# A change to a kernel

A Trainium2 kernel in raw Bass. Each change is traced through the code before it is run; then its result is given, and at the end why.

## The inputs

From the reference program:

~~~python
D_MODEL = 2048
BATCH = 1
SEQ = 256
DEPTH = 2
CHUNK = 64
N_EVEN = (DEPTH + 1) // 2
N_ODD = DEPTH // 2
A_HEADS = 8
A_DK = 128
A_DV = 128
A_WIDTH = A_HEADS * A_DV
B_GROUPS = 8
B_GROUP_DIM = 128
B_WIDTH = B_GROUPS * B_GROUP_DIM
SGU_BLOCK = 128
AB_IN = 4 * A_WIDTH + 2 * B_WIDTH
AB_MIX = A_WIDTH + B_WIDTH
C_HEADS = 32
C_KV_HEADS = 4
C_GROUP = C_HEADS // C_KV_HEADS
HEAD_DIM = 64
WINDOW = 128
WINDOW_CHUNKS = WINDOW // CHUNK
KW = WINDOW_CHUNKS * CHUNK
QKV_DIM = (C_HEADS + 2 * C_KV_HEADS) * HEAD_DIM
ATTN_SCALE = HEAD_DIM ** -0.5
NUM_BUCKETS = 32
MAX_DISTANCE = 128
D_FF = -(-8 * D_MODEL // (3 * 256)) * 256
EPS = 1e-6
kernel_name = "hybrid_hgrn2_sgu_swa_sink_trunk"
_drawn_inputs = setup_inputs
def setup_inputs(seed: int = 0) -> dict:
    key = jax.random.key(seed)
    ks = jax.random.split(key, 17)
    f32 = jnp.float32
    nrm = lambda k, shape, s: jax.random.normal(k, shape, f32) * s
    return {
        "x": nrm(ks[0], (BATCH, SEQ, D_MODEL), 1.0),
        "mix_norm": 1.0 + nrm(ks[1], (DEPTH, D_MODEL), 0.02),
        "ffn_norm": 1.0 + nrm(ks[2], (DEPTH, D_MODEL), 0.02),
        "final_norm": 1.0 + nrm(ks[3], (D_MODEL,), 0.02),
        "w_ab_in": nrm(ks[4], (N_EVEN, D_MODEL, AB_IN), D_MODEL ** -0.5),
        "a_lb_raw": nrm(ks[5], (N_EVEN, A_HEADS * A_DK), 1.0),
        "a_out_norm": 1.0 + nrm(ks[6], (N_EVEN, A_WIDTH), 0.02),
        "b_v_norm": 1.0 + nrm(ks[7], (N_EVEN, B_WIDTH), 0.02),
        "b_spatial_w": nrm(ks[8], (N_EVEN, B_GROUPS, SGU_BLOCK, SGU_BLOCK), SGU_BLOCK ** -0.5),
        "b_spatial_b": 1.0 + nrm(ks[9], (N_EVEN, B_GROUPS, SGU_BLOCK), 0.1),
        "w_ab_out": nrm(ks[10], (N_EVEN, AB_MIX, D_MODEL), AB_MIX ** -0.5),
        "w_qkv": nrm(ks[11], (N_ODD, D_MODEL, QKV_DIM), D_MODEL ** -0.5),
        "c_sinks": nrm(ks[12], (N_ODD, C_HEADS), 0.5),
        "w_c_out": nrm(ks[13], (N_ODD, C_HEADS * HEAD_DIM, D_MODEL), (C_HEADS * HEAD_DIM) ** -0.5),
        "rel_bias": nrm(ks[14], (NUM_BUCKETS, C_HEADS), 0.5),
        "w_ffn_in": nrm(ks[15], (DEPTH, D_MODEL, 2 * D_FF), D_MODEL ** -0.5),
        "w_ffn_out": nrm(ks[16], (DEPTH, D_FF, D_MODEL), D_FF ** -0.5),
    }
def setup_inputs(seed=0):
    import zlib
    import numpy as np
    out = dict(_drawn_inputs(seed))
    spreads = {}
    factors = {'mix_norm': 2.891,
     'ffn_norm': 8.621,
     'final_norm': 25.416,
     'a_out_norm': 18.354,
     'b_v_norm': 22.985,
     'c_sinks': 179.03,
     'b_spatial_b': 3.789,
     'rel_bias': 8.0}
    for name, (base, spread) in spreads.items():
        noise = np.random.default_rng([zlib.crc32(name.encode()), seed]).standard_normal(out[name].shape)
        drawn = base * np.exp(spread * noise) if base else spread * noise
        out[name] = __import__('jax').numpy.asarray(drawn.astype(out[name].dtype))
    for name, factor in factors.items():
        out[name] = (out[name] * factor).astype(out[name].dtype)
    return out
~~~

## The kernel

This version passes the check below. Parts that the changes do not touch are left out, as marked.

~~~python
from contextlib import ExitStack
import concourse.bass as bass
import numpy as np
from concourse import mybir
F32 = mybir.dt.float32
F32R = mybir.dt.float32r
I32 = mybir.dt.int32
ALU = mybir.AluOpType
ACT = mybir.ActivationFunctionType
AX = mybir.AxisListType
P = 128
D = 2048
T = 256
NT = T // P
KT = D // P
W = 512
GROUPS = D // W
HEADS = 8
CHUNK = 64
D_FF = 5632
FB = D_FF // W
# ... lines 22 to 32 left out
EPS = 1e-6
# ... lines 34 to 38 left out
R_ABO = R_AB + AB_ROUNDS
R_F0 = R_ABO + GROUPS
# ... lines 41 to 44 left out
R_F1 = R_CO + GROUPS
AB_COLS = [1024, 1536, 0, 512, 2048, 2560, 5120, 5632, 4096, 4608, 3072, 3584]
F_R, Q_R, I_R, V_R, U_R, GATE_R = range(0, 12, 2)
# ... lines 48 to 51 left out
def shape_constants():
    s = np.arange(P)[:, None]
    t = np.arange(P)[None, :]
    mats = [s == t, (s <= t) & (s // CHUNK == t // CHUNK)]
    mats += [(s // (2 * b) == t // (2 * b)) & (s // b % 2 == 0) & (t // b % 2 == 1) for b in LEVELS]
    rel = np.arange(3 * CHUNK - 1) - (2 * CHUNK - 1)
    n = np.abs(rel)
    far = np.log(np.maximum(n, 1).astype(np.float32) / np.float32(8)) / np.float32(np.log(16.0)) * np.float32(8)
# ... lines 60 to 68 stand in the diff
        def sb(name, shape, dt=F32, at=None):
            size = -(-4 * int(np.prod(shape[1:])) // 32) * 32
            if at is None:
                at = place[0]
                place[0] += size
            return nc.alloc_sbuf_tensor_at(name, shape, dt, offset=at)
        def sem(name):
            return ctx.enter_context(nc.semaphore(name))
        raw = sb("raw", [P, RAWS, 2 * W])
        w_hi = sb("w_hi", [P, RING, 2 * W], F32R)
        w_lo = sb("w_lo", [P, RING, 2 * W], F32R)
        x = sb("x", [P, NT, D])
        xT_hi = sb("xT_hi", [P, KT, T], F32R)
# ... lines 82 to 88 stand in the diff
        rms = sb("rms", [P, 5, NT])
        rstd = sb("rstd", [P, 5, NT])
        o_sum = sb("o_sum", [P, NT, HEADS])
        o_rstd = sb("o_rstd", [P, NT, HEADS])
        v_sum = sb("v_sum", [P, NT, 1])
# ... lines 94 to 96 left out
        far = sb("far", [P, 2, HEADS])
# ... lines 98 to 107 left out
        bvn = sb("bvn", [P, 1024], at=bias_at)
        KB = 1024
        at_mix = scratch
        E = sb("E", [P, NT, 1024], at=at_mix)
        G = sb("G", [P, NT, 1024], at=at_mix + 8 * KB)
        kT = sb("kT", [P, NT, 1024], at=at_mix + 16 * KB)
        qT = sb("qT", [P, NT, 1024], at=at_mix + 24 * KB)
        mixT_hi = sb("mixT_hi", [P, KT, T], F32R, at=at_mix)
        mixT_lo = sb("mixT_lo", [P, KT, T], F32R, at=at_mix + 16 * KB)
        r1 = at_mix + 32 * KB
        lf = sb("lf", [P, NT, 1024], at=r1)
        kk = sb("kk", [P, NT, 1024], at=r1 + 8 * KB)
        att = sb("att", [P, 3, 1024], at=r1)
        swT = sb("swT", [P, HEADS, P], at=bias_at + 4 * KB)
        v_a = sb("v_a", [P, NT, 1024], at=r1 + 12 * KB)
        f_raw = sb("f_raw", [P, NT, 1024], at=r1 + 16 * KB)
        q_tok = sb("q_tok", [P, NT, 1024], at=r1 + 20 * KB)
        v_b = sb("v_b", [P, NT, 1024], at=r1 + 20 * KB)
        mixB_hi = sb("mixB_hi", [P, HEADS, T], F32R, at=bias_at)
        mixB_lo = sb("mixB_lo", [P, HEADS, T], F32R, at=r1 + 20 * KB)
# ... lines 128 to 134 stand in the diff
        hT_lo = sb("hT_lo", [P, 4, T], F32R, at=at_mix + 8 * KB)
        fnorm = sb("fnorm", [P, D], at=at_mix + 12 * KB)
        q_c = sb("q_c", [P, 2, NT, W], at=r1)
        qT_c = sb("qT_c", [P, 2, 4, 4, CHUNK], at=r1 + 8 * KB)
        k_c = sb("k_c", [P, NT, C_KV, 2, HD], at=r1 + 16 * KB)
        kT_c = sb("kT_c", [P, C_KV, T], at=r1 + 20 * KB)
        v_c = sb("v_c", [P, 3, C_KV * HD], at=r1 + 24 * KB)
        probs = sb("probs", [P, 4, 4, P], at=r1 + 28 * KB)
        pT = sb("pT", [P, 4, 4, P], at=r1 + 36 * KB)
        assert end <= nc.sbuf_usable_end, (end, nc.sbuf_usable_end)
        rel_dram = nc.dram_tensor("rel_dram", [C_HEADS, CHUNK, 192], F32, kind="Internal").ap()
        ps = ctx.enter_context(nc.psum_tensor("ps", [P, 8, W], F32))
        PAIR = [ps[:, 2 * i:2 * i + 2, :] for i in range(4)]
        SIDE = [PAIR[2], PAIR[3]]
        flat = [pair.rearrange("p b n -> p (b n)") for pair in PAIR]
        side = flat[2:]
        ident = consts[:, C_IDENT, :]
# ... lines 152 to 163 stand in the diff
        xT_ready = sem("xT_ready")
        squares = sem("squares")
        mean_ready, root_ready, rstd_ready = sem("mean_ready"), sem("root_ready"), sem("rstd_ready")
        ab_read = sem("ab_read")
        f_chain = sem("f_chain")
        f_step, lf_ready = sem("f_step"), sem("lf_ready")
        kdiff_ready, k_ready = sem("kdiff_ready"), sem("k_ready")
        item_done = sem("item_done")
        side_free = [sem("side_a_free"), sem("side_b_free")]
        att_clear = sem("att_clear")
        e_ready, exp_done, scaled = sem("e_ready"), sem("exp_done"), sem("scaled")
        v_squares, v_mean, v_root, v_normed = sem("v_squares"), sem("v_mean"), sem("v_root"), sem("v_normed")
        v_rs = sem("v_rs")
# ... lines 177 to 183 stand in the diff
        v_mid_in, sink_ready = sem("v_mid_in"), sem("sink_ready")
        c_done = sem("c_done")
        kT_ready, qTc_ready = sem("kT_ready"), sem("qTc_ready")
        logit_ready, top_step, top_ready = sem("logit_ready"), sem("top_step"), sem("top_ready")
        exp_ready, sinke_ready, den_step, probs_ready = (
            sem("exp_ready"), sem("sinke_ready"), sem("den_step"), sem("probs_ready"))
        pT_ready, ch_ready, cT_ready = sem("pT_ready"), sem("ch_ready"), sem("cT_ready")
        fnorm_in, weighted, y_ready, y1_ready, stored = (
            sem(n) for n in ("fnorm_in", "weighted", "y_ready", "y1_ready", "stored"))
        block = ctx.enter_context(nc.Block())
        @block.sync
        def _(sp):
            ab_w = w_ab_in[0].rearrange("(k p) n -> p k n", p=P)
            abo_w = w_ab_out[0].rearrange("(k p) n -> p k n", p=P)
            qkv_w = w_qkv[0].rearrange("(k p) n -> p k n", p=P)
            co_w = w_c_out[0].rearrange("(k p) n -> p k n", p=P)
            def load(r, s, view, k0, col):
                if not (isinstance(r, int) and r == 0 and s < RAWS):
                    sp.wait_ge(lo_ready, r * RING + (s + 1 - RAWS))
                sp.dma_start(raw[:, s % RAWS, :].rearrange("p (k n) -> p k n", k=2),
                             view[:, bass.ds(k0, 2), bass.ds(col, W)]).then_inc(landed[s % RAWS], 16)
            def load_round(r, view, col, first=0):
                for s in range(first, RING):
                    load(r, s, view, 2 * s, col)
            def load_output(base, view, order):
                for c, (n, k0) in enumerate(order):
                    load(base + c // RING, c % RING, view, k0, n * W)
# ... lines 211 to 218 stand in the diff
            load(0, 3, ab_w, 6, AB_COLS[0])
            load_x(2)
            load_x(3)
            load_round(0, ab_w, AB_COLS[0], first=RAWS)
# ... lines 223 to 225 left out
            def load_ffn(layer, base):
                w1 = w_ffn_in[layer].rearrange("(k p) n -> p k n", p=P)
                w2 = w_ffn_out[layer].rearrange("(k p) n -> p k n", p=P)
                def down(r, f):
                    for s in range(RING):
                        load(r, s, w2, f * 4 + s % 2 * 2, s // 2 * W)
                load_round(base, w1, 0)
                load_round(base + 1, w1, D_FF)
                if layer == 0:
                    sp.wait_ge(rel_out, 16)
                    for j in range(C_KV):
                        for h2 in range(2):
                            for pp in range(2):
                                head = 8 * j + 2 * pp + h2
                                src = bass.AP(tensor=rel_dram.tensor,
                                              offset=rel_dram.offset + head * CHUNK * 192 + CHUNK - 1,
                                              ap=[[191, CHUNK], [4 * CHUNK * 192, 2], [1, P]])
                                sp.dma_start(bias[pp * CHUNK:(pp + 1) * CHUNK, j, h2, :, :], src).then_inc(bias_in, 16)
                with sp.Fori(2, FB + 1) as m:
                    load_round(m * 3 + (base - 4), w1, (m - 1) * W)
                    load_round(m * 3 + (base - 3), w1, m * W + (D_FF - W))
# ... lines 247 to 254 left out
            for g in range(GROUPS):
                sp.wait_ge(y_ready, g + 1)
                sp.wait_ge(y1_ready, g + 1)
                sp.dma_start(ov[:, :, g * W:(g + 1) * W], x[:, :, g * W:(g + 1) * W]).then_inc(stored, 16)
            sp.wait_ge(stored, 16 * GROUPS)
# ... lines 260 to 265 stand in the diff
                act.wait_ge(landed[s % RAWS], r * (16 * RING // RAWS) + 16 * (s // RAWS + 1))
                if not (isinstance(r, int) and r == 0):
                    act.wait_ge(chunk_used, r * RING + (s + 1 - RING))
                act.activation(w_hi[:, s, :], raw[:, s % RAWS, :], ACT.Copy).then_inc(hi_ready, 1)
# ... lines 270 to 273 left out
            def ahead(r, s):
                for c in range(done[0], r * RING + s + 1):
                    hi(c // RING, c % RING)
                    done[0] = c + 1
            def xT_his(phase, g, banks):
                for b in range(2):
                    act.wait_ge(xt_done, 8 * phase + 2 * g + b + 1)
                    for h in range(2):
                        k = 4 * g + 2 * b + h
                        ins = act.mul(xT_hi[:, k, :], banks[:, b, h * T:(h + 1) * T],
                                      cols[:, COLS[phase] + k:COLS[phase] + k + 1])
                    ins.then_inc(xh_ready, 1)
            def square_group(phase, g):
                for t in range(NT):
                    n = 2 * (GROUPS * phase + g) + t
                    if n:
                        act.wait_ge(squares, n)
                    act.activation(junk[:, :], x[:, t, g * W:(g + 1) * W], ACT.Square,
                                   accum_out=ssq[:, phase, t, g:g + 1]).then_inc(squares, 1)
            def root(phase):
# ... lines 294 to 315 stand in the diff
                for t in range(NT):
                    ins = act.activation(dst[:, t, c0:c0 + W], PAIR[r % 2][:, t, :], fn,
                                         scale=rstd[:, 0, t:t + 1])
                ins.then_inc(ab_read, 1)
# ... lines 320 to 322 left out
            reads = {F_R: (ACT.Identity, f_raw), Q_R: (ACT.Silu, q_tok), I_R: (ACT.Identity, v_a),
                     V_R: (ACT.Gelu, v_b), U_R: (ACT.Gelu, u_b), GATE_R: (ACT.Silu, gate)}
            def read(r):
                read_round(r, *reads[r // 2 * 2], r % 2 * W)
            for r in range(1, AB_ROUNDS):
                if r == 5:
                    ahead(5, 1)
                    for t in range(NT):
                        act.wait_ge(item_done, 5 + t)
                        act.copy(qT[:, t, :], side[t]).then_inc(side_free[t], 1)
                ahead(r, 5)
                if r == 1:
                    act.wait_ge(rstd_ready, 1)
                if r - 1 == I_R:
# ... lines 337 to 344 stand in the diff
                    act.dma_start(rel_dram[:, :, 0:191],
                                  relv[:, 0:191].rearrange("h (o r) -> h o r", o=1).broadcast_to([C_HEADS, CHUNK, 191])
                                  ).then_inc(rel_out, 16)
                    act.wait_ge(ab_read, 2)
                    act.wait_ge(ones_set, 1)
# ... lines 350 to 361 left out
                if r == 3:
                    for t in range(NT):
                        act.wait_ge(item_done, t + 1)
                        act.copy(G[:, t, :], side[t]).then_inc(side_free[t], 1)
# ... lines 366 to 368 left out
                if r == V_R + 2:
                    act.wait_ge(ab_read, V_R + 2)
# ... lines 371 to 375 left out
                    act.activation(v_rstd[:, :, :], v_rstd[:, :, :], ACT.Sqrt).then_inc(v_root, 1)
            def turned_his(item, hi_part, k0, scale):
                act.wait_ge(item_done, item + 1)
                for b in range(2):
                    for h in range(2):
                        k = k0 + 2 * b + h
                        ins = act.mul(hi_part[:, k, :], SIDE[item % 2][:, b, h * T:(h + 1) * T], scale(k))
                    ins.then_inc(mh_ready, 1)
            R = R_ABO
            ahead(R, 3)
            turned_his(22, mixB_hi, 0, lambda k: ones[:, 0:1])
            turned_his(23, mixB_hi, 4, lambda k: ones[:, 0:1])
            ahead(R, 5)
            read(11)
            for t in range(NT):
                exp_level(14 + t, t, 128)
            ahead(R, 7)
            act.wait_ge(item_done, 27)
            act.copy(att[:, 2, :], side[0]).then_inc(side_free[0], 1)
# ... lines 395 to 404 stand in the diff
                for n, (r, s) in enumerate(((b + 2, 6), (b + 3, 1), (b + 3, 7), (b + 4, 7))):
                    ahead(r, s)
                    xT_his(phase, n, PAIR[pairs[n]])
                    square_group(phase, n)
# ... lines 409 to 414 left out
            def hT_his(f, layer):
                for b in range(2):
                    act.wait_ge(ht_done, f * 2 + (2 * FB * layer + b + 1))
                    for h in range(2):
                        ins = act.copy(hT_hi[:, 2 * b + h, :], PAIR[1][:, b, h * T:(h + 1) * T])
# ... lines 420 to 446 left out
            def read_kv():
                act.wait_ge(chunk_used, RING * (R_QKV + 1))
                for t in range(NT):
# ... lines 450 to 452 left out
                    ins = act.mul(v_c[:, t, :], PAIR[0][:, t, C_KV * HD:W], rstd[:, 2, t:t + 1])
# ... lines 454 to 470 left out
            def read_pT(j):
                act.wait_ge(c_done, c_item(j, "pT"))
                act.copy(pT[:, 2:4, :, :].rearrange("p n h q -> p (n h q)"), side[1]).then_inc(pT_ready, 1)
# ... lines 474 to 478 left out
            def read_qT(j):
                act.wait_ge(c_done, c_item(j, "qT"))
                act.copy(qT_c[:, j % 2, :, :, :].rearrange("p n k q -> p k n q"),
                         side[1].rearrange("p (k n q) -> p k n q", k=4, n=4)).then_inc(qTc_ready, 1)
# ... lines 483 to 503 left out
            act.dma_start(fnorm[:, :], final_norm.rearrange("(a n) -> a n", a=1).broadcast_to([P, D])).then_inc(fnorm_in, 16)
            ffn(1, R_F1)
            ahead(R_F1 + FFN_ROUNDS - 1, 7)
            for g in range(GROUPS):
# ... lines 508 to 511 left out
            for g in range(GROUPS):
                c = slice(g * W, (g + 1) * W)
# ... lines 514 to 516 left out
        def _(dve):
# ... lines 518 to 524 left out
            def ahead(r, s):
                for c in range(done[0], r * RING + s + 1):
                    lo(c // RING, c % RING)
                    done[0] = c + 1
            def xT_los(phase, g, banks):
                for b in range(2):
                    dve.wait_ge(xh_ready, 8 * phase + 2 * g + b + 1)
                    for h in range(2):
                        k = 4 * g + 2 * b + h
                        ins = dve.scalar_tensor_tensor(
                            out=xT_lo[:, k, :], in0=banks[:, b, h * T:(h + 1) * T],
                            scalar=cols[:, COLS[phase] + k:COLS[phase] + k + 1], in1=xT_hi[:, k, :],
                            op0=ALU.mult, op1=ALU.subtract)
                    ins.then_inc(xT_ready, 1)
            def norm(phase):
                dve.wait_ge(squares, 2 * GROUPS * (phase + 1))
                dve.tensor_reduce(rms[:, phase, :], ssq[:, phase, :, :], AX.X, ALU.add).then_inc(f_chain, 1)
                f_count[0] += 1
                dve.wait_ge(f_chain, f_count[0])
                dve.tensor_scalar(rms[:, phase, :], rms[:, phase, :], 1.0 / D, EPS, ALU.mult, ALU.add).then_inc(mean_ready, 1)
                dve.wait_ge(root_ready, phase + 1)
                dve.reciprocal(rstd[:, phase, :], rms[:, phase, :]).then_inc(rstd_ready, 1)
            f_count = [0]
            def after(ins):
                f_count[0] += 1
# ... lines 550 to 562 stand in the diff
                    dve.wait_ge(item_done, item + 7)
                else:
                    dve.wait_ge(lf_ready, 2)
                g = G[:, t, :].rearrange("p (m two b) -> p m two b", two=2, b=b)
                e = E[:, t, :].rearrange("p (m two b) -> p m two b", two=2, b=b)
                end_ = g[:, :, 0, b - 1:b].broadcast_to([P, 1024 // (2 * b), b])
                if b < CHUNK:
# ... lines 570 to 573 left out
            def scale_qk(item, t, b):
                dve.wait_ge(exp_done, item + 1)
                e = E[:, t, :].rearrange("p (m two b) -> p m two b", two=2, b=b)
                for odd, src in ((1, qT), (0, kT)):
                    v = src[:, t, :].rearrange("p (m two b) -> p m two b", two=2, b=b)
                    ins = dve.tensor_tensor(e[:, :, odd, :], e[:, :, odd, :], v[:, :, odd, :], ALU.mult)
                ins.then_inc(scaled, 1)
            def keep(item, t, mask):
                dve.wait_ge(item_done, item + 1)
                m = consts[:, mask:mask + 1, :].bitcast(I32).broadcast_to([P, HEADS, P])
                dve.copy_predicated(att[:, t, :].rearrange("p (h t) -> p h t", h=HEADS), m,
                                    side[t].rearrange("p (h t) -> p h t", h=HEADS)).then_inc(side_free[t], 1)
            for r in range(1, AB_ROUNDS):
                if r == 4:
                    ahead(4, 0)
                    for t in range(NT):
                        dve.wait_ge(item_done, 3 + t)
                        dve.tensor_copy(kT[:, t, :], side[t]).then_inc(side_free[t], 1)
# ... lines 592 to 601 stand in the diff
                        dve.wait_ge(f_step, 5 + t)
                        dve.scalar_tensor_tensor(out=lf[:, t, :], in0=f_raw[:, t, :], scalar=0.0, in1=E[:, t, :],
                                                 op0=ALU.min, op1=ALU.subtract).then_inc(lf_ready, 1)
                        dve.wait_ge(lf_ready, t + 1)
                        dve.tensor_tensor(kk[:, t, :], lf[:, t, :], f_raw[:, t, :], ALU.subtract).then_inc(kdiff_ready, 1)
                if r >= 5:
                    if r == 5:
                        dve.wait_ge(att_clear, 1)
                        dve.wait_ge(mask_in, 16)
# ... lines 611 to 617 left out
                if r == V_R + 2:
                    dve.wait_ge(v_squares, 1)
                    dve.tensor_scalar(v_rstd[:, :, :], v_sum[:, :, :], 1.0 / 1024, EPS, ALU.mult, ALU.add).then_inc(v_mean, 1)
                    dve.wait_ge(v_root, 1)
                    after(dve.reciprocal(v_sum[:, :, :], v_rstd[:, :, :]))
                    dve.wait_ge(bvn_in, 16)
                    for t in range(NT):
                        ins = dve.scalar_tensor_tensor(out=v_b[:, t, :], in0=v_b[:, t, :], scalar=v_sum[:, t, :],
                                                       in1=bvn[:, :], op0=ALU.mult, op1=ALU.mult)
                    ins.then_inc(v_normed, 1)
            R = R_ABO
            dve.wait_ge(ab_read, 10)
            for t in range(NT):
                dve.wait_ge(item_done, 21 + t)
                for g in range(HEADS):
                    c = slice(g * P, (g + 1) * P)
                    ins = dve.scalar_tensor_tensor(out=u_b[:, t, c], in0=side[t][:, c],
                                                   scalar=cols[:, 72 + g:73 + g], in1=u_b[:, t, c],
                                                   op0=ALU.add, op1=ALU.mult)
                ins.then_inc(side_free[t], 1)
            def turned_los(n, item, hi_part, lo_part, k0, scale):
                for b in range(2):
                    dve.wait_ge(mh_ready, 2 * n + b + 1)
                    for h in range(2):
                        k = k0 + 2 * b + h
                        ins = dve.scalar_tensor_tensor(out=lo_part[:, k, :], in0=SIDE[item % 2][:, b, h * T:(h + 1) * T],
                                                       scalar=scale(k), in1=hi_part[:, k, :],
                                                       op0=ALU.mult, op1=ALU.subtract)
                    ins.then_inc(mixT_ready, 1)
            ahead(R, 3)
            turned_los(0, 22, mixB_hi, mixB_lo, 0, lambda k: ones[:, 0:1])
            turned_los(1, 23, mixB_hi, mixB_lo, 4, lambda k: ones[:, 0:1])
            ahead(R, 5)
            for t in range(NT):
                keep(24 + t, t, C_MASK + 6)
            g0 = G[:, 0, :].rearrange("p (h c b) -> p h c b", h=HEADS, c=2)
            g1 = G[:, 1, :].rearrange("p (h c b) -> p h c b", h=HEADS, c=2)
            e0 = E[:, 0, :].rearrange("p (h c b) -> p h c b", h=HEADS, c=2)
            e1 = E[:, 1, :].rearrange("p (h c b) -> p h c b", h=HEADS, c=2)
            last0 = g0[:, :, 1, CHUNK - 1:CHUNK]
            after(dve.tensor_tensor(far[:, 0, :], g0[:, :, 0, CHUNK - 1], g0[:, :, 1, CHUNK - 1], ALU.add))
            dve.tensor_tensor(e0[:, :, 0, :], far[:, 0, :].rearrange("p (h o) -> p h o", o=1).broadcast_to([P, HEADS, CHUNK]),
                              g0[:, :, 0, :], ALU.subtract)
            dve.tensor_tensor(e0[:, :, 1, :], last0.broadcast_to([P, HEADS, CHUNK]), g0[:, :, 1, :],
                              ALU.subtract).then_inc(e_ready, 1)
# ... lines 663 to 688 stand in the diff
                for t in range(NT):
                    ins = dve.tensor_tensor(x[:, t, n * W:(n + 1) * W], x[:, t, n * W:(n + 1) * W],
                                            banks[:, t, :], ALU.add)
                ins.then_inc(x_added, 1)
            def output_rounds(b, phase, pairs, order):
                ends = [max(c for c, (m, _) in enumerate(order) if m == n) for n in range(GROUPS)]
                def add(n):
                    dve.wait_ge(chunk_used, RING * b + ends[n] + 1)
                    add_group(n, PAIR[pairs[n]])
                def turned(n):
                    xT_los(phase, n, PAIR[pairs[n]])
                ahead(b + 2, 1)
                add(0)
                ahead(b + 2, 5)
                add(1)
# ... lines 704 to 708 left out
                add(2)
# ... lines 710 to 712 left out
                add(3)
# ... lines 714 to 716 left out
            def hidden(f, layer, base):
                dve.wait_ge(chunk_used, RING * (base + 2) if isinstance(f, int) else f * (3 * RING) + RING * (base + 1))
                for t in range(NT):
                    dve.wait_ge(silu_ready, f * 2 + (2 * FB * layer + t + 1))
                    dve.scalar_tensor_tensor(out=hid[:, t, :], in0=PAIR[1][:, t, :],
                                             scalar=rstd[:, 2 * layer + 1, t:t + 1], in1=hid[:, t, :],
                                             op0=ALU.mult, op1=ALU.mult).then_inc(hid_ready, 1)
            def hT_los(f, layer):
                for b in range(2):
                    dve.wait_ge(hh_ready, f * 2 + (2 * FB * layer + b + 1))
                    for h in range(2):
                        ins = dve.tensor_tensor(hT_lo[:, 2 * b + h, :], PAIR[1][:, b, h * T:(h + 1) * T],
                                                hT_hi[:, 2 * b + h, :], ALU.subtract)
                    ins.then_inc(hT_ready, 1)
            def ffn(layer, base):
# ... lines 732 to 734 left out
                with dve.Fori(1, FB) as f:
# ... lines 736 to 742 left out
                    for n in range(GROUPS):
# ... lines 744 to 771 left out
            dve.wait_ge(sink_in, 16)
# ... lines 773 to 805 left out
            def read_pT(j):
                dve.wait_ge(c_done, c_item(j, "pT"))
                dve.tensor_copy(pT[0:CHUNK, 0, :, :].rearrange("p h q -> p (h q)"), ps[0:CHUNK, 4, :])
                dve.tensor_copy(pT[:, 1, :, :].rearrange("p h q -> p (h q)"), ps[:, 5, :]).then_inc(pT_ready, 1)
# ... lines 810 to 819 left out
            dve.tensor_copy(kT_c[:, :, :].rearrange("p j t -> p (j t)"), side[0]).then_inc(kT_ready, 1)
# ... lines 821 to 844 left out
            for g in range(GROUPS):
                if g:
                    add_last(g, r)
                c = slice(g * W, (g + 1) * W)
                for t in range(NT):
                    dve.wait_ge(squares, 2 * (4 * GROUPS + g) + t + 1)
                    ins = dve.tensor_tensor(x[:, t, c], x[:, t, c], fnorm[:, c], ALU.mult)
# ... lines 852 to 854 left out
            for g in range(GROUPS):
                c = slice(g * W, (g + 1) * W)
                dve.wait_ge(weighted, g + 1)
                dve.tensor_scalar(x[:, 0, c], x[:, 0, c], rstd[:, 4, 0:1], None, ALU.mult).then_inc(y_ready, 1)
        @block.tensor
        def _(pe):
            def chunk(r, s, a_hi, a_lo, banks, k0, first, last):
                pe.wait_ge(lo_ready, r * RING + (s + 1))
                for h in range(2):
                    for t in range(NT):
                        ts = slice(t * P, (t + 1) * P)
                        for i, (a, w) in enumerate(((a_hi, w_hi), (a_hi, w_lo), (a_lo, w_hi))):
                            ins = pe.matmul(banks[:, t, :], a[:, k0 + h, ts], w[:, s, h * W:(h + 1) * W],
# ... lines 868 to 875 left out
                    chunks(r, s, s + 1, xT_hi, xT_lo, PAIR[0])
                    if s in between:
                        between[s]()
            def turn_x(phase, g, banks, added):
# ... lines 880 to 885 stand in the diff
                            ins = pe.transpose(banks[:, b, h * T + t * P:h * T + (t + 1) * P], x[:, t, c:c + P], ident)
# ... lines 887 to 899 stand in the diff
                pe.wait_ge(xT_ready, 8)
                pe.matmul(ps[0:32, 4, 0:191], relb[:, :], onehot[:, 0:191], start=True, stop=True).then_inc(relv_done, 1)
            fresh_round(0, 0, {7: early})
            chunks(1, 0, 8, xT_hi, xT_lo, PAIR[1])
            def side_item(item):
                if item >= 2:
                    pe.wait_ge(side_free[item % 2], item // 2)
                return side[item % 2]
            def pair_products(item, t, lhs, rhs):
                dst = side_item(item)
                for h in range(HEADS):
# ... lines 911 to 913 left out
            def turn_tokens(item, src):
                dst = side_item(item)
                for h in range(HEADS):
                    c = slice(h * P, (h + 1) * P)
                    ins = pe.transpose(dst[:, c], src[:, c], ident)
                ins.then_inc(item_done, 1)
            X = (xT_hi, xT_lo)
            pe.wait_ge(ab_read, 1)
            chunks(2, 0, 8, *X, PAIR[0])
            pe.wait_ge(relv_ready, 1)
            for t in range(NT):
                pe.wait_ge(lf_ready, t + 1)
                dst = side_item(t)
                for h in range(HEADS):
# ... lines 928 to 930 left out
            pe.wait_ge(ab_read, 2)
            chunks(3, 0, 3, *X, PAIR[1])
# ... lines 933 to 935 left out
            chunks(3, 3, 8, *X, PAIR[1])
            pe.wait_ge(ab_read, 3)
            chunks(4, 0, 4, *X, PAIR[0])
            pe.wait_ge(ab_read, 4)
# ... lines 940 to 953 stand in the diff
                    pe.wait_ge(ab_read, i * 2 + (half + 4))
                    chunks(i * 2 + (half + 5), 0, 8, *X, PAIR[(half + 1) % 2])
                    for t in range(NT):
                        pe.wait_ge(side_free[t], i * 2 + (4 + half))
                        pe.wait_ge(scaled, i * 4 + (2 * half + t + 1))
                        for h in range(HEADS):
                            c = slice(h * P, (h + 1) * P)
                            ins = pe.matmul(side[t][:, c], E[:, t, c], E[:, t, c], start=True, stop=True)
                        ins.then_inc(item_done, 1)
# ... lines 963 to 969 stand in the diff
                    c = slice(g * P, (g + 1) * P)
                    ins = pe.matmul(dst[:, c], swT[:, g, :], v_b[:, t, c], start=True, stop=True)
                ins.then_inc(item_done, 1)
            chunks(11, 2, 6, *X, PAIR[1])
            def turn_mix(item, src, n):
                for k in range(4):
                    for t in range(NT):
                        c = (n * 4 + k) * P
                        ins = pe.transpose(SIDE[item % 2][:, k // 2, k % 2 * T + t * P:k % 2 * T + (t + 1) * P],
                                           src[:, t, c:c + P], ident)
                ins.then_inc(item_done, 1)
            pe.wait_ge(side_free[0], 11)
            pe.wait_ge(side_free[1], 11)
            turn_mix(22, u_b, 0)
            turn_mix(23, u_b, 1)
            chunks(11, 6, 8, *X, PAIR[1])
            for t in range(NT):
                pe.wait_ge(scaled, 12 + t + 1)
                pe.wait_ge(mixT_ready, 2 + 2 * t)
                for h in range(HEADS):
                    c = slice(h * P, (h + 1) * P)
                    ins = pe.matmul(side[t][:, c], E[:, t, c], E[:, t, c], start=True, stop=True)
# ... lines 992 to 998 left out
            def abo(first, last):
                output_chunks(R_ABO, ABO_ORDER, ABO_PAIRS, first, last)
            def turning(phase, n, pairs):
                return lambda: turn_x(phase, n, PAIR[pairs[n]], x_count(phase, 0, n))
            def later_groups(base, phase, pairs, order):
                go = lambda first, last: output_chunks(base, order, pairs, first, last)
                go(16, 17)
                turning(phase, 0, pairs)()
                go(17, 20)
                turning(phase, 1, pairs)()
                go(20, 26)
                turning(phase, 2, pairs)()
                go(26, 32)
            pe.wait_ge(ab_read, 11)
            abo(0, 3)
            pe.wait_ge(scaled, 16)
            pe.wait_ge(side_free[0], 12)
            for h in range(HEADS):
                c = slice(h * P, (h + 1) * P)
                ins = pe.matmul(side[0][:, c], E[:, 0, c], E[:, 1, c], start=True, stop=True)
            ins.then_inc(item_done, 1)
            pe.wait_ge(side_free[1], 12)
            for h in range(HEADS):
                c = slice(h * P, (h + 1) * P)
                ins = pe.matmul(side[1][:, c], att[:, 0, c], v_a[:, 0, c], start=True, stop=True)
            ins.then_inc(item_done, 1)
            abo(3, 4)
            pe.wait_ge(side_free[0], 13)
            for h in range(HEADS):
                c = slice(h * P, (h + 1) * P)
                pe.matmul(side[0][:, c], att[:, 2, c], v_a[:, 0, c], start=True, stop=False)
# ... lines 1030 to 1039 stand in the diff
                abo(s, s + 1)
            later_groups(R_ABO, 1, ABO_PAIRS, ABO_ORDER)
            def turn_hidden(f, layer):
                pe.wait_ge(hid_ready, f * 2 + (2 * FB * layer + 2))
                for b in range(2):
                    for h in range(2):
                        for t in range(NT):
                            c = (2 * b + h) * P
                            ins = pe.transpose(PAIR[1][:, b, h * T + t * P:h * T + (t + 1) * P], hid[:, t, c:c + P], ident)
                    ins.then_inc(ht_done, 1)
            def down(r, f, layer, first, last):
                phase = 2 * layer + 1
                for s in range(first, last):
# ... lines 1053 to 1055 left out
                    if s % 2 == 0:
                        pe.wait_ge(x_added, f * 4 + (x_count(phase, 0, 3) + n - 1))
                    chunk(r, s, hT_hi, hT_lo, SIDE[n % 2], s % 2 * 2, s % 2 == 0, s % 2 == 1)
            def ffn(layer, base, between):
                phase = 2 * layer + 1
                pe.wait_ge(xT_ready, 8 * phase + 4)
                fresh_round(base, 8 * phase, between)
                chunks(base + 1, 0, 8, *X, PAIR[1])
                with pe.Fori(1, FB) as f:
                    r = f * 3 + (base - 1)
                    pe.wait_ge(silu_ready, f * 2 + 2 * FB * layer)
                    chunks(r, 0, 3, *X, PAIR[0])
                    turn_hidden(f - 1, layer)
                    chunks(r, 3, 8, *X, PAIR[0])
                    pe.wait_ge(hT_ready, f * 2 + 2 * FB * layer)
                    chunks(r + 1, 0, 8, *X, PAIR[1])
# ... lines 1072 to 1083 left out
            chunks(Q + 1, 0, 3, *X, PAIR[1])
            pe.wait_ge(qkv_read, 1)
            for j in range(C_KV):
                for t in range(NT):
                    ins = pe.transpose(side[0][:, j * T + t * P:j * T + (t + 1) * P],
                                       k_c[:, t, j, :, :].rearrange("p a d -> p (a d)"), ident)
            ins.then_inc(c_done, 1)
            chunks(Q + 1, 3, 8, *X, PAIR[1])
            def turn_q(j):
# ... lines 1093 to 1095 left out
                for k in range(4):
                    for t in range(NT):
                        ins = pe.transpose(side[1][:, k * T + t * P:k * T + (t + 1) * P],
                                           q_c[:, j % 2, t, k * P:(k + 1) * P], ident)
# ... lines 1100 to 1125 left out
            def probs_values(j):
# ... lines 1127 to 1129 left out
                for n in range(4):
                    keys = CHUNK if n == 0 else P
                    tile_ = (0, 0, 2, 1)[n]
                    for h2 in range(2):
                        ins = pe.matmul(SIDE[0][h2 * HD:(h2 + 1) * HD, n // 2, n % 2 * T:(n % 2 + 1) * T],
# ... lines 1135 to 1138 left out
            for j in range(C_KV - 1):
                r = Q + 2 + j
                pe.wait_ge(qkv_read, j + 1)
                chunks(r, 0, 3, *X, PAIR[j % 2])
                turn_q(j)
                chunks(r, 3, 6, *X, PAIR[j % 2])
                if j >= 1:
                    turn_probs(j - 1)
                chunks(r, 6, 7, *X, PAIR[j % 2])
                if j >= 1:
                    probs_values(j - 1)
                chunks(r, 7, 8, *X, PAIR[j % 2])
# ... lines 1151 to 1175 left out
def x_count(phase, blocks, g):
    return phase // 2 * (GROUPS * (FB + 1)) + GROUPS * blocks + g + 1
def c_item(j, step):
# ... lines 1179 to 1181 left out
    for i in range(C_KV):
        order.append((i, "qT"))
        if i:
            order += [(i - 1, "pT"), (i - 1, "o")]
# ... lines 1186 to 1200 stand in the diff
    trunk(nc, *args, out)
    r = run_bass_kernel_spmd(nc, [arrays], core_ids=[0])
    return r.results[0]["out"]
~~~

## The check

Each version is built for the chip and then run in the instruction-level simulator with its race detector on. The run must end, and the outputs must be finite and agree with the reference within bounds. A version can fail by a data race, a semaphore race, a deadlock, NaN or inf, wrong values, a read of memory that it has not written, or a refusal by the build. The simulator fills memory that was never written with NaN and refuses most reads of bytes that still belong to an earlier tile. The race detector takes semaphore waits and drains, with what follows from them, as order. Queue order serves between TensorE's matmuls and transposes, except in the row-tile case below; on another engine it does not order a compute instruction's write after an earlier compute instruction's read, whatever the distance. It also counts as data races, when nothing orders them, two engines on one PSUM bank and 32-partition quadrant, reads included; two matmuls from different row tiles of one tiling mode into one bank and quadrant; and two Pool instructions in which different Q7 cores both read or both write the same 16 partitions, the cores being counted from each operand's start partition. A wait on an engine's compute instruction covers its earlier compute instructions. Most reads of SBUF or PSUM bytes last written under another tensor's name are refused, padding included.

## Change 1, to the kernel above

~~~diff
--- before.py
+++ after.py
@@ -60,9 +60,8 @@
     bucket = np.where(rel > 0, 16, 0) + np.where(n < 8, n, np.minimum(8 + far.astype(np.int32), 15))
     onehot = np.arange(32)[:, None] == bucket[None, :]
     return np.stack(mats, 1).astype(np.float32), onehot.astype(np.float32)
-def trunk(nc, x_in, mix_norm, ffn_norm, final_norm, w_ab_in, a_lb_raw, a_out_norm, b_v_norm,
-          b_spatial_w, b_spatial_b, w_ab_out, w_qkv, c_sinks, w_c_out, rel_bias,
-          w_ffn_in, w_ffn_out, consts_in, onehot_in, out):
+def trunk(nc, x_in, final_norm, w_ab_in, a_lb_raw, b_v_norm, w_ab_out, w_qkv, c_sinks, w_c_out,
+          rel_bias, w_ffn_in, w_ffn_out, cols_in, spatial_in, consts_in, onehot_in, out):
     ctx = ExitStack()
     with ctx:
         place = [nc.sbuf_base + 31 - (nc.sbuf_base + 31) % 32]
@@ -82,7 +81,6 @@
         xT_lo = sb("xT_lo", [P, KT, T], F32R)
         consts = sb("consts", [P, N_CONST, P])
         junk = sb("junk", [P, W])
-        rows = junk
         cols = sb("cols", [P, 80])
         ones = sb("ones", [P, 8])
         ssq = sb("ssq", [P, 5, NT, GROUPS])
@@ -128,7 +126,6 @@
         o_sq = sb("o_sq", [P, NT, 1024], at=at_mix + 8 * KB)
         u_b = sb("u_b", [P, NT, 1024], at=r1 + 28 * KB)
         gate = sb("gate", [P, NT, 1024], at=r1 + 36 * KB)
-        sw = sb("sw", [P, HEADS, P], at=r1 + 36 * KB)
         end = r1 + 44 * KB
         hid = sb("hid", [P, NT, W], at=at_mix)
         hT_hi = sb("hT_hi", [P, 4, T], F32R, at=at_mix + 4 * KB)
@@ -152,12 +149,11 @@
         landed = [sem(f"landed{i}") for i in range(RAWS)]
         hi_ready, lo_ready, chunk_used = sem("hi_ready"), sem("lo_ready"), sem("chunk_used")
         x_in_s = [sem(f"x_in{i}") for i in range(GROUPS)]
-        const_in, mask_in, vec_in, sw_in, relb_in, sink_in, bvn_in = (
-            sem(n) for n in ("const_in", "mask_in", "vec_in", "sw_in", "relb_in", "sink_in", "bvn_in"))
+        const_in, mask_in, cols_in_s, sw_in, relb_in, sink_in, bvn_in = (
+            sem(n) for n in ("const_in", "mask_in", "cols_in", "sw_in", "relb_in", "sink_in", "bvn_in"))
         ones_set = sem("ones_set")
-        cols_done, cols_ready = sem("cols_done"), sem("cols_ready")
         relv_done, relv_ready, rel_out, bias_in = sem("relv_done"), sem("relv_ready"), sem("rel_out"), sem("bias_in")
-        swT_done, swT_read, swT_ready = sem("swT_done"), sem("swT_read"), sem("swT_ready")
+        swT_zeroed = sem("swT_zeroed")
         x_added = sem("x_added")
         xt_done = sem("xt_done")
         xh_ready = sem("xh_ready")
@@ -177,7 +173,6 @@
         ob_ready, o_squares, o_mean, o_root, o_rs, oa_ready = (
             sem(n) for n in ("ob_ready", "o_squares", "o_mean", "o_root", "o_rs", "oa_ready"))
         mh_ready, mixT_ready = sem("mh_ready"), sem("mixT_ready")
-        far_ready = sem("far_ready")
         silu_ready, hid_ready = sem("silu_ready"), sem("hid_ready")
         ht_done, hh_ready, hT_ready = sem("ht_done"), sem("hh_ready"), sem("hT_ready")
         qkv_read = sem("qkv_read")
@@ -211,8 +206,9 @@
             xv = x_in[0].rearrange("(t p) d -> p t d", p=P)
             def load_x(g):
                 sp.dma_start(x[:, :, g * W:(g + 1) * W], xv[:, :, g * W:(g + 1) * W]).then_inc(x_in_s[g], 16)
-            load_x(0)
             load(0, 0, ab_w, 0, AB_COLS[0])
+            for b in range(2):
+                sp.dma_start(x[:, :, b * T:(b + 1) * T], xv[:, :, b * T:(b + 1) * T]).then_inc(x_in_s[0], 16)
             load(0, 1, ab_w, 2, AB_COLS[0])
             load_x(1)
             load(0, 2, ab_w, 4, AB_COLS[0])
@@ -260,6 +256,8 @@
         @block.gpsimd
         def _(pool):
             pool.memset(ones[:, :], 1.0).then_inc(ones_set, 1)
+            pool.wait_ge(ones_set, 1)
+            pool.memset(swT[CHUNK:P, :, 0:CHUNK], 0.0).then_inc(swT_zeroed, 1)
         @block.scalar
         def _(act):
             def hi(r, s):
@@ -294,22 +292,21 @@
                 act.wait_ge(mean_ready, phase + 1)
                 act.activation(rms[:, phase, :], rms[:, phase, :], ACT.Sqrt).then_inc(root_ready, 1)
             act.dma_start(consts[:, 0:C_MASK, :], consts_in[:, 0:C_MASK, :]).then_inc(const_in, 16)
-            act.dma_start(rows[0:32, 0:P], mix_norm.rearrange("l (k p) -> (l k) p", p=P)).then_inc(vec_in, 16)
-            act.dma_start(rows[32:64, 0:P], ffn_norm.rearrange("l (k p) -> (l k) p", p=P)).then_inc(vec_in, 16)
-            act.dma_start(rows[64:72, 0:P], a_out_norm[0].rearrange("(k p) -> k p", p=P)).then_inc(vec_in, 16)
-            act.dma_start(rows[72:80, 0:P], b_spatial_b[0]).then_inc(vec_in, 16)
-            act.wait_ge(cols_ready, 1)
+            act.dma_start(cols[:, :], cols_in).then_inc(cols_in_s, 16)
+            act.wait_ge(cols_in_s, 16)
             for g in range(GROUPS):
                 xT_his(0, g, PAIR[g])
                 ahead(0, 2 * g + 1)
             act.dma_start(relb[:, :], rel_bias).then_inc(relb_in, 16)
             act.dma_start(onehot[:, 0:191], onehot_in).then_inc(relb_in, 16)
             act.dma_start(consts[:, C_MASK:N_CONST, :], consts_in[:, C_MASK:N_CONST, :]).then_inc(mask_in, 16)
-            act.dma_start(sw[:, :, :], b_spatial_w[0].rearrange("g t s -> t g s")).then_inc(sw_in, 16)
+            act.dma_start(swT[0:CHUNK, :, :], spatial_in[0:CHUNK]).then_inc(sw_in, 16)
+            act.dma_start(swT[CHUNK:P, :, CHUNK:P], spatial_in[CHUNK:P, :, CHUNK:P]).then_inc(sw_in, 16)
             act.dma_start(bvn[:, :], b_v_norm[0:1, :].broadcast_to([P, 1024])).then_inc(bvn_in, 16)
             act.dma_start(sink_rows[:, :], c_sinks[0:1, :].broadcast_to([P, C_HEADS])).then_inc(sink_in, 16)
             for g in range(GROUPS):
                 square_group(0, g)
+                ahead(1, g)
             root(0)
             def read_round(r, fn, dst, c0):
                 act.wait_ge(chunk_used, RING * (r + 1))
@@ -337,8 +334,6 @@
                     act.wait_ge(k_ready, 2)
                 if r - 1 == V_R:
                     act.wait_ge(item_done, 6)
-                if r - 1 == GATE_R:
-                    act.wait_ge(swT_ready, 1)
                 read(r - 1)
                 if r == 2:
                     act.wait_ge(relv_ready, 1)
@@ -395,10 +390,10 @@
             for t in range(NT):
                 act.wait_ge(item_done, 28 + t)
                 act.activation(o_sq[:, t, :], side[(1 + t) % 2], ACT.Square).then_inc(o_squares, 1)
-            ahead(R + 1, 1)
-            act.wait_ge(o_mean, 1)
-            act.activation(o_rstd[:, :, :], o_rstd[:, :, :], ACT.Sqrt).then_inc(o_root, 1)
-            ahead(R + 1, 4)
+                ahead(R + 1, 2 * t)
+                act.wait_ge(o_mean, t + 1)
+                act.activation(o_rstd[:, t, :], o_rstd[:, t, :], ACT.Sqrt).then_inc(o_root, 1)
+                ahead(R + 1, 2 * t + 1)
             turned_his(29, mixT_hi, 0, lambda k: cols[:, 64 + k:65 + k])
             turned_his(30, mixT_hi, 4, lambda k: cols[:, 64 + k:65 + k])
             def output_rounds(b, phase, pairs):
@@ -550,13 +545,14 @@
                 ins.then_inc(f_chain, 1)
                 dve.wait_ge(f_chain, f_count[0])
             dve.wait_ge(ones_set, 1)
-            dve.wait_ge(cols_done, 1)
-            dve.tensor_copy(cols[:, :], ps[:, 7, 0:80]).then_inc(cols_ready, 1)
+            dve.wait_ge(cols_in_s, 16)
             for g in range(GROUPS):
                 xT_los(0, g, PAIR[g])
                 ahead(0, 2 * g + 1)
+            ahead(1, 2)
             dve.wait_ge(relv_done, 1)
             dve.tensor_copy(relv[:, 0:191], ps[0:32, 4, 0:191]).then_inc(relv_ready, 1)
+            ahead(1, 3)
             norm(0)
             def diffs(item, t, b):
                 if item >= 2:
@@ -592,10 +588,6 @@
                     dve.memset(att[:, 0:2, :], 0.0).then_inc(att_clear, 1)
                 if r == 5:
                     ahead(5, 3)
-                    dve.wait_ge(swT_done, 1)
-                    dve.tensor_copy(swT[:, :, :].rearrange("p g t -> p (g t)"), side[1]).then_inc(swT_read, 1)
-                    dve.wait_ge(swT_read, 1)
-                    dve.memset(swT[CHUNK:P, :, 0:CHUNK], 0.0).then_inc(swT_ready, 1)
                 ahead(r, 5)
                 if r == 2:
                     for t in range(NT):
@@ -663,26 +655,26 @@
             dve.tensor_copy(e1[:, :, 0, :], g1[:, :, 0, :])
             dve.tensor_tensor(e1[:, :, 1, :], g1[:, :, 1, :],
                               g1[:, :, 0, CHUNK - 1:CHUNK].broadcast_to([P, HEADS, CHUNK]), ALU.add).then_inc(e_ready, 1)
-            ahead(R, 7)
             dve.wait_ge(exp_done, 15)
             dve.tensor_tensor(E[:, 0, :], E[:, 0, :], kT[:, 0, :], ALU.mult).then_inc(scaled, 1)
             dve.wait_ge(exp_done, 16)
             dve.tensor_tensor(E[:, 1, :], E[:, 1, :], qT[:, 1, :], ALU.mult).then_inc(scaled, 1)
-            ahead(R + 1, 1)
-            dve.wait_ge(o_squares, 2)
-            after(dve.tensor_reduce(o_sum[:, :, :], o_sq[:, :, :].rearrange("p t (h d) -> p t h d", h=HEADS), AX.X, ALU.add))
-            dve.tensor_scalar(o_rstd[:, :, :], o_sum[:, :, :], 1.0 / P, EPS, ALU.mult, ALU.add).then_inc(o_mean, 1)
-            dve.wait_ge(o_root, 1)
-            after(dve.reciprocal(o_sum[:, :, :], o_rstd[:, :, :]))
-            dve.wait_ge(ab_read, 12)
+            ahead(R, 7)
             for t in range(NT):
+                dve.wait_ge(o_squares, t + 1)
+                after(dve.tensor_reduce(o_sum[:, t, :], o_sq[:, t, :].rearrange("p (h d) -> p h d", h=HEADS), AX.X, ALU.add))
+                dve.tensor_scalar(o_rstd[:, t, :], o_sum[:, t, :], 1.0 / P, EPS, ALU.mult, ALU.add).then_inc(o_mean, 1)
+                ahead(R + 1, 2 * t)
+                dve.wait_ge(o_root, t + 1)
+                after(dve.reciprocal(o_sum[:, t, :], o_rstd[:, t, :]))
+                dve.wait_ge(ab_read, 12)
                 for h in range(HEADS):
                     c = slice(h * P, (h + 1) * P)
                     ins = dve.scalar_tensor_tensor(out=gate[:, t, c], in0=side[(1 + t) % 2][:, c],
                                                    scalar=o_sum[:, t, h:h + 1], in1=gate[:, t, c],
                                                    op0=ALU.mult, op1=ALU.mult)
                 ins.then_inc(side_free[(1 + t) % 2], 1)
-            ahead(R + 1, 4)
+                ahead(R + 1, 2 * t + 1)
             turned_los(2, 29, mixT_hi, mixT_lo, 0, lambda k: cols[:, 64 + k:65 + k])
             turned_los(3, 30, mixT_hi, mixT_lo, 4, lambda k: cols[:, 64 + k:65 + k])
             def add_group(n, banks):
@@ -880,6 +872,8 @@
                 if added:
                     pe.wait_ge(x_added, added)
                 for b in range(2):
+                    if phase == 0 and g == 0:
+                        pe.wait_ge(x_in_s[0], 16 * (b + 1))
                     for h in range(2):
                         for t in range(NT):
                             c = (4 * g + 2 * b + h) * P
@@ -887,13 +881,9 @@
                     ins.then_inc(xt_done, 1)
             pe.wait_ge(const_in, 16)
             for g in range(GROUPS):
-                pe.wait_ge(x_in_s[g], 16)
-                if g == 3:
-                    pe.wait_ge(cols_ready, 1)
+                if g:
+                    pe.wait_ge(x_in_s[g], 16)
                 turn_x(0, g, PAIR[g], 0)
-                if g == 0:
-                    pe.wait_ge(vec_in, 16 * 4)
-                    pe.transpose(ps[:, 7, 0:80], rows[0:80, 0:P], ident[0:80, 0:80]).then_inc(cols_done, 1)
             pe.wait_ge(xT_ready, 2)
             def early():
                 pe.wait_ge(relb_in, 32)
@@ -940,14 +930,8 @@
             for t in range(NT):
                 turn_tokens(4 + t, q_tok[:, t, :])
             chunks(4, 4, 6, *X, PAIR[0])
-            pe.wait_ge(sw_in, 16)
-            pe.wait_ge(side_free[1], 3)
-            for g in range(HEADS):
-                ins = pe.transpose(side[1][:, g * P:(g + 1) * P], sw[:, g, :], ident)
-            ins.then_inc(swT_done, 1)
             chunks(4, 6, 8, *X, PAIR[0])
             pair_products(6, 0, kT[:, 0, :], qT[:, 0, :])
-            pe.wait_ge(swT_read, 1)
             pair_products(7, 1, kT[:, 1, :], qT[:, 1, :])
             with pe.Fori(0, 3) as i:
                 for half in range(2):
@@ -963,7 +947,8 @@
             pe.wait_ge(ab_read, 10)
             chunks(11, 0, 2, *X, PAIR[1])
             pe.wait_ge(v_normed, 1)
-            pe.wait_ge(swT_ready, 1)
+            pe.wait_ge(sw_in, 32)
+            pe.wait_ge(swT_zeroed, 1)
             for t in range(NT):
                 dst = side_item(20 + t)
                 for g in range(HEADS):
@@ -1030,10 +1015,11 @@
                 ins = pe.matmul(side[0][:, c], att[:, 1, c], v_a[:, 1, c], start=False, stop=True)
             ins.then_inc(item_done, 1)
             pe.wait_ge(ab_read, 12)
-            abo(4, 8)
+            abo(4, 7)
             pe.wait_ge(side_free[1], 13)
             pe.wait_ge(side_free[0], 14)
             turn_mix(29, gate, 0)
+            abo(7, 8)
             turn_mix(30, gate, 1)
             for s in range(8, 16):
                 pe.wait_ge(mixT_ready, 4 + s % 4 + 1)
@@ -1186,15 +1172,18 @@
         order.append((i, "logits"))
     order += [(C_KV - 1, "pT"), (C_KV - 1, "o")]
     return 2 + order.index((j, step))
-NAMES = ["x", "mix_norm", "ffn_norm", "final_norm", "w_ab_in", "a_lb_raw", "a_out_norm", "b_v_norm",
-         "b_spatial_w", "b_spatial_b", "w_ab_out", "w_qkv", "c_sinks", "w_c_out", "rel_bias",
-         "w_ffn_in", "w_ffn_out"]
+NAMES = ["x", "final_norm", "w_ab_in", "a_lb_raw", "b_v_norm", "w_ab_out", "w_qkv", "c_sinks",
+         "w_c_out", "rel_bias", "w_ffn_in", "w_ffn_out"]
+VECTORS = ["mix_norm", "ffn_norm", "a_out_norm", "b_spatial_b"]
 def kernel(**inputs):
     import concourse.bacc as bacc
     from concourse.bass_utils import run_bass_kernel_spmd
     nc = bacc.Bacc("TRN2", target_bir_lowering=False, num_devices=1, dynamic_dma_scratch_size=1024)
     consts, onehot = shape_constants()
     arrays = {f"in_{n}": np.ascontiguousarray(inputs[n]) for n in NAMES}
+    vectors = np.concatenate([np.asarray(inputs[n]).reshape(-1, P) for n in VECTORS])
+    arrays["cols_in"] = np.ascontiguousarray(vectors.T)
+    arrays["spatial_in"] = np.ascontiguousarray(np.asarray(inputs["b_spatial_w"])[0].transpose(2, 0, 1))
     arrays["consts"], arrays["onehot"] = consts, onehot
     args = [nc.dram_tensor(n, a.shape, F32, kind="ExternalInput").ap() for n, a in arrays.items()]
     out = nc.dram_tensor("out", (1, T, D), F32, kind="ExternalOutput").ap()
~~~

### Trace

1. The diff, hunk by hunk.
 - `trunk` signature and `NAMES`: four vectors become `cols_in`, the spatial weight becomes `spatial_in`.
 - `rows` (alias of `junk`) and `sw` (at `r1 + 36 * KB`) go.
 - Semaphores: `vec_in`, `cols_done`, `cols_ready`, `swT_done`, `swT_read`, `swT_ready`, `far_ready` go; `cols_in_s` and `swT_zeroed` come.
 - Sync queue: chunk 0 loads first, then `load_x(0)` becomes two DMAs of 256 columns, both incrementing `x_in_s[0]`.
 - Pool: a memset of `swT[64:128, :, 0:64]`.
 - ScalarE: one DMA to `cols`, two to `swT`; `ahead(1, g)` among the squares; the gate wait goes; the `o_` chain is split by t.
 - VectorE: cols copy and swT copy/memset go; `ahead(1, 2)` and `ahead(1, 3)` come; `ahead(R, 7)` moves; the `o_` chain is split by t.
 - TensorE: waits on `x_in_s[0]` move inside `turn_x`; cols and sw transposes go; `sw_in` 32 and `swT_zeroed` waits; `abo(7, 8)` moves between the turns of the gate.
 - Host: `cols_in` and `spatial_in` are built.

2. Arguments. `NAMES` gives x, final_norm, w_ab_in, a_lb_raw, b_v_norm, w_ab_out, w_qkv, c_sinks, w_c_out, rel_bias, w_ffn_in, w_ffn_out, then cols_in, spatial_in, consts, onehot. The signature has the same order. Closed.

3. cols values. The old rows were mix_norm 0..31, ffn_norm 32..63, a_out_norm 64..71, b_spatial_b 72..79, then transposed. `np.concatenate` over `VECTORS` gives 32+32+8+8 = 80 rows, and `.T` is [128, 80]. ScalarE and VectorE both wait on `cols_in_s` at 16, from a single DMA. Closed.

4. x group 0. Does `pe.wait_ge(x_in_s[0], 16 * (b + 1))` name the DMA whose bytes it needs? The sync queue issues, with nothing between them, `for b in range(2): sp.dma_start(x[:, :, b * T:(b + 1) * T], ...).then_inc(x_in_s[0], 16)`. DMA A writes columns 0..255, DMA B columns 256..511. Both count on one semaphore, and both may be in flight. The tensor queue, at g = 0, b = 0, waits for 16 and transposes columns `(2b + h) * P` = 0 and 128, the bytes of A. At b = 1 it waits for 32 and reads 256 and 384.
 The Trainium skill's DMA page says a DMA's 16 comes as separate increments by engines that finish independently, and that two DMAs in flight sharing one semaphore let a wait on the first's total pass through the second's early increments. Here 15 from A and 1 from B make 16 while part of A is still landing.

5. Does anything else order A before B's increments? The wait before them belongs to no x DMA: `load(0, 0, ...)` skips its wait since r is 0 and s < RAWS. No `sp.wait_ge` stands between A and B. Being on one queue does not help either: the same page says completion is not FIFO per issuing engine. Before `turn_x`, TensorE waits only on `const_in`, which concerns another DMA. The suspicion follows through: the wait at 16 can be met by different increments.

6. Compare the other shared DMA counts. `relb_in` is waited at 32 for two DMAs, `sw_in` at 32 for two, `stored` at its full 64. Each waits for the whole total. `landed[s % RAWS]` is reused only after `lo_ready`, which follows the previous landing. Only the new wait at 16 is partial. The wait at 32 for b = 1 is sound, and ScalarE's later squares of x follow `xt_done` at 2, hence 32.

7. swT contents. Host transpose (2, 0, 1) of [g, t, s] gives [s, g, t], the layout the old transpose of `sw` made. DMA one covers s 0..63 whole, DMA two covers s 64..127, t 64..127, and the memset covers s 64..127, t 0..63. They are disjoint and together complete. TensorE waits on `sw_in` 32 and `swT_zeroed` 1 before item 20. `mixB_hi` overwrites those bytes after item_done 23, past items 20 and 21. Whether lines 98 to 107 keep something early in bias_at + 4 KB is left out, so no claim is made there.

8. Removed swT steps. `pair_products(7, ...)` lost `swT_read`; `side_item(7)` waits `side_free[1]` at 3, from items 1, 3 and 5. The transposes using side[1] are gone. Closed. The gate wait protected `sw`, which no longer exists.

9. Bank 7. The cols transpose wrote `ps[:, 7, 0:80]`, so g = 3 waited for `cols_ready`. Both are gone together. Closed.

10. Early weights. ScalarE's hi(1, s) needs chunk_used s + 1. TensorE consumes round 0 once VectorE finishes `ahead(0, 7)`, before `ahead(1, 2)`. Raw for (1, 3) needs lo_ready 8 if RAWS is 4, also already reached. ScalarE reaches `root(0)` after (1, 3), VectorE reaches `norm(0)` after its own (1, 3). `early` needs xT_ready 8 and relb_in 32, both issued earlier. No cycle.

11. The `o_` chain. t = 0: item_done 28 gives side[1], Square, o_squares 1, reduce, o_mean 1, Sqrt, o_root 1, reciprocal, gate, side_free[1] 13. Weight chunks (R+1, 0..1) need chunk_used up to (R, 1), done in `abo(0, 3)`. t = 1: item_done 29, side[0], side_free[0] 14; chunks (R+1, 2..3) need (R, 3), done by `abo(3, 4)`. The o_sum overwrite is ordered through o_mean and o_root.

12. TensorE order there. `abo(4, 7)` and `abo(7, 8)` need lo up to (R, 7), done by VectorE before the t loop. `turn_mix(29, ...)` waits for both side_free counts, so both gate tiles are complete. `mixT_hi` overlays `E` and `o_sq` after item_done 30, past the reductions. Closed.

13. Weighing. The layout changes, removed waits and split chains close. One fault stands: the first TensorE wait on `x_in_s[0]` at 16, with two DMAs counting on it at once. It is met at the very start, on every schedule as an ambiguous wait; the possible stale read of x behind it is its consequence. The unseen placement in bias_at stays a lesser doubt. The forecast is a semaphore race at that wait.

Verdict before the run: it fails with a semaphore race (chance of passing: 10 in 100).

### Result

The version failed with a semaphore race.

~~~text
SemaphoreRace: PE (I-4117) waits for semaphore $107 x_in0 >= 16, which can be met by SP (I-112) (incremented it to 16) and also by SP (I-113) (incremented it to 32): on hardware the wait may pass after either.
~~~

## Trying a fix

Step 4 found this: semaphore $107 is `x_in_s[0]`, I-112 and I-113 are the two half loads of group 0, and I-4117 is TensorE's wait at 16. A repair gives the second half its own semaphore, which keeps the early start on the first.

~~~diff
--- before.py
+++ after.py
@@ -150,4 +150,5 @@
         hi_ready, lo_ready, chunk_used = sem("hi_ready"), sem("lo_ready"), sem("chunk_used")
         x_in_s = [sem(f"x_in{i}") for i in range(GROUPS)]
+        x_half = [x_in_s[0], sem("x_in0_right")]
         const_in, mask_in, cols_in_s, sw_in, relb_in, sink_in, bvn_in = (
             sem(n) for n in ("const_in", "mask_in", "cols_in", "sw_in", "relb_in", "sink_in", "bvn_in"))
@@ -209,5 +210,5 @@
             load(0, 0, ab_w, 0, AB_COLS[0])
             for b in range(2):
-                sp.dma_start(x[:, :, b * T:(b + 1) * T], xv[:, :, b * T:(b + 1) * T]).then_inc(x_in_s[0], 16)
+                sp.dma_start(x[:, :, b * T:(b + 1) * T], xv[:, :, b * T:(b + 1) * T]).then_inc(x_half[b], 16)
             load(0, 1, ab_w, 2, AB_COLS[0])
             load_x(1)
@@ -874,5 +875,5 @@
                 for b in range(2):
                     if phase == 0 and g == 0:
-                        pe.wait_ge(x_in_s[0], 16 * (b + 1))
+                        pe.wait_ge(x_half[b], 16)
                     for h in range(2):
                         for t in range(NT):
~~~

Each half of group 0 now has one DMA and one wait at its full 16, so neither wait can be met by the other load. ScalarE's squares still follow both through `xt_done` at 2. The added semaphore is covered by those the change removed. What remains is a second fault that the first stop hid, perhaps in the early weight chunks, the `swT` placement or the split `o_` chain; their printed waits close, so a pass is likely. Chance of passing: 87 in 100.

The patched version passed the check.

The pass confirms that the two loads sharing one count were the fault, and that the early weight chunks, the `swT` placement and the split `o_` chain hid no second fault that the check finds; the patched version was not run on a chip. The patch cures the fault. It adds no wait and keeps both half loads in flight together, and gives up nothing but one more semaphore. No other printed wait needs the same mending.

## Why change 1 failed

The deciding rule is that a wait counts increments and does not know whose they are, so with two unordered DMAs on one semaphore only the full total tells that either has landed. The simulator's message and the DMA page of the Trainium skill both bear it out. Before the change `load_x(0)` was the only DMA on its semaphore, so 16 was its full total.

A chip can be harmed: by that page, TensorE may transpose part of columns 0 to 255 before they land. How often this would happen is not run.

The trace in hindsight. The forecast was right, by the real cause. Steps 4 and 5 decided it, and both hold. Step 10 assumed "if RAWS is 4", since the constant is not printed, though `load(0, 3, ...)` before `first=RAWS` fits it. Step 7 left the early contents of the `bias_at` area open. The patched version does not alter that area or `swT`, so its pass settles that doubt for the simulator, and bears out steps 8 to 12 there.

To carry over. When one load is split into several DMAs that stay in flight together, check each wait on their semaphore: a wait below the full total does not say which DMA has landed, whatever the issue order.
